# A change to a kernel

A Trainium2 kernel in Tile. Each change is traced through the code before it is run; then its result is given, and at the end why.

## The inputs

From the reference program:

~~~python
D_MODEL = 1024
BATCH = 1
SEQ = 256
DEPTH = 1
POOL_WIDTH = D_MODEL // 2
POOL_WINDOWS = (2, 4, 8, 16)
POOL_GROUPS = len(POOL_WINDOWS)
POOL_GROUP_DIM = POOL_WIDTH // POOL_GROUPS
HEAD_DIM = 64
ATTN_WIDTH = D_MODEL - POOL_WIDTH
ATTN_HEADS = ATTN_WIDTH // HEAD_DIM
MIX_WIDTH = POOL_WIDTH + ATTN_WIDTH
MOBA_BLOCK = 256
MOBA_TOPK = 3
Q_CHUNK = 128
ROPE_THETA = 10000.0
MEM_LEN = 256
XATTN_HEADS = 4
XATTN_HEAD_DIM = D_MODEL // XATTN_HEADS
D_FF = 2816
CONV_WIDTH = 3
EPS = 1e-6
kernel_name = 'hybrid_pool_moba_xattn_convffn'
_drawn_inputs = setup_inputs
def setup_inputs(seed: int = 0) -> dict:
    key = jax.random.key(seed)
    ks = jax.random.split(key, 24)
    f32 = jnp.float32
    def nrm(k, shape, scale):
        return jax.random.normal(k, shape, f32) * scale
    def gain(k, shape):
        return 1.0 + 0.1 * jax.random.normal(k, shape, f32)
    L = DEPTH
    return {
        'x': jax.random.normal(ks[0], (BATCH, SEQ, D_MODEL), f32),
        'mem': jax.random.normal(ks[1], (BATCH, MEM_LEN, D_MODEL), f32),
        'norm_mix_g': gain(ks[2], (L, D_MODEL)),
        'w_in': nrm(ks[3], (L, D_MODEL, POOL_WIDTH + 3 * ATTN_WIDTH), D_MODEL ** -0.5),
        'pool_w': nrm(ks[4], (L, POOL_GROUPS, POOL_GROUP_DIM, POOL_GROUP_DIM), POOL_GROUP_DIM ** -0.5),
        'pool_scale': gain(ks[5], (L, POOL_WIDTH)),
        'q_norm_g': gain(ks[6], (L, HEAD_DIM)),
        'k_norm_g': gain(ks[7], (L, HEAD_DIM)),
        'w_out': nrm(ks[8], (L, MIX_WIDTH, D_MODEL), MIX_WIDTH ** -0.5),
        'norm_xattn_g': gain(ks[9], (L, D_MODEL)),
        'norm_mem_g': gain(ks[10], (L, D_MODEL)),
        'w_xq': nrm(ks[11], (L, D_MODEL, D_MODEL), D_MODEL ** -0.5),
        'w_xkv': nrm(ks[12], (L, D_MODEL, 2 * D_MODEL), D_MODEL ** -0.5),
        'xq_norm_g': gain(ks[13], (L, XATTN_HEAD_DIM)),
        'xk_norm_g': gain(ks[14], (L, XATTN_HEAD_DIM)),
        'w_xo': nrm(ks[15], (L, D_MODEL, D_MODEL), D_MODEL ** -0.5),
        'norm_ffn_g': gain(ks[16], (L, D_MODEL)),
        'w_up': nrm(ks[17], (L, D_MODEL, 2 * D_FF), D_MODEL ** -0.5),
        'conv_w': nrm(ks[18], (L, CONV_WIDTH, 2 * D_FF), CONV_WIDTH ** -0.5),
        'conv_b': nrm(ks[19], (L, 2 * D_FF), 0.01),
        'w_down': nrm(ks[20], (L, D_FF, D_MODEL), D_FF ** -0.5),
    }
def setup_inputs(seed=0):
    import zlib
    import numpy as np
    out = dict(_drawn_inputs(seed))
    spreads = {}
    factors = {'q_norm_g': 4.457,
     'k_norm_g': 4.672,
     'norm_xattn_g': 5.819,
     'norm_mem_g': 4.079,
     'xq_norm_g': 5.522,
     'xk_norm_g': 5.912,
     'conv_b': 28.457,
     'norm_ffn_g': 2.77}
    for name, (base, spread) in spreads.items():
        noise = np.random.default_rng([zlib.crc32(name.encode()), seed]).standard_normal(out[name].shape)
        drawn = base * np.exp(spread * noise) if base else spread * noise
        out[name] = __import__('jax').numpy.asarray(drawn.astype(out[name].dtype))
    for name, factor in factors.items():
        out[name] = (out[name] * factor).astype(out[name].dtype)
    return out
~~~

## The kernel

This version passes the check below.

~~~python
from contextlib import ExitStack
import numpy as np
import concourse.bass as bass
import concourse.tile as tile
from concourse import mybir
from concourse._compat import with_exitstack
F32 = mybir.dt.float32
F32R = mybir.dt.float32r
I32 = mybir.dt.int32
AF = mybir.ActivationFunctionType
ALU = mybir.AluOpType
AX = mybir.AxisListType
P = 128
D = 1024
S = 256
KT = D // P
TT = S // P
DFF = 2816
NFF = DFF // P
HEADS = 8
HD = 64
XH = 4
XD = 256
WINDOWS = (2, 4, 8, 16)
EPS = 1e-6
UNIT = 1024
NEG = -float(2.0 ** 100)
LOOK = 4
LOOKS = [4, 4, 4, 4, 2, 3, 4, 2, 4, 4, 4, 1]
HOLD = [3, 1, 0]
RAW = 3
MISC = 8
FIRST = 4
WAIT_MEAN = [0]
WAIT_STAT = [2, 14, 8, 0, 0, 30]
WAIT_ROPE = [6, 6, 0]
WAIT_QK = [12, 14, 11, 25, 0, 2]
WAIT_V = [2, 10]
WAIT_MEM = [2, 2]
WAIT_SCORE = [5, 4, 0, 9, 1, 6]
WAIT_ATTN = [2, 6, 0]
WAIT_POOL = [1, 6, 0, 7, 1, 5, 2, 2, 1]
WAIT_KEY = [0, 8, 7, 2, 0, 13, 5]
WAIT_R1 = [6]
WAIT_X = [3, 0, 0, 0, 10, 0, 6, 13, 8]
WAIT_VALUE = [32]
WAIT_R2 = [6, 6, 1, 0, 1]
WAIT_LOW = [2]
WAIT_UP = [6, 4, 5, 7, 9, 8]
WAIT_LAST = [0, 1, 2, 1, 2, 1]
N_LAST = 3
SCALED = 3
WARM = 8
C_GMIX, C_X = 0, KT
FIRST_X = [0] + [C_X + k * S for k in (1, 2, 4, 8)]
FIRST_W = [0, 512, 1024, 1536, 2048]
C_GMEM, C_GX, C_GFFN = (C_X + KT * S + 8 * i for i in range(3))
C_GXQ = C_GFFN + KT
C_GXK, C_PS = C_GXQ + 2, C_GXQ + 4
C_CW = C_PS + 4
C_CB = C_CW + 3 * 2 * NFF
C_SCAL = C_CB + 2 * NFF
T_ID, T_MASK = 0, 128
T_COS, T_SIN = 384, 512
T_GQ, T_GQS, T_GK, T_GKS = 640, 704, 768, 832
T_CNT = 896
T_COLS = 960
@with_exitstack
def block_kernel(ctx: ExitStack, tc: tile.TileContext, wpack: bass.AP, xpack: bass.AP, scal: bass.AP,
                 memT: bass.AP, table: bass.AP, out: bass.AP):
    nc = tc.nc
    pe, act, dve, pool = nc.tensor, nc.scalar, nc.vector, nc.gpsimd
    const = ctx.enter_context(tc.tile_pool(name="const", bufs=1))
    wring = ctx.enter_context(tc.tile_pool(name="wring", bufs=1))
    pairs = ctx.enter_context(tc.tile_pool(name="pairs", bufs=4))
    temps = ctx.enter_context(tc.tile_pool(name="temps", bufs=1))
    small = ctx.enter_context(tc.tile_pool(name="small", bufs=1))
    psum = ctx.enter_context(tc.tile_pool(name="psum", bufs=1, space=bass.MemoryType.PSUM))
    ctx.enter_context(tc.manual_schedule())
    turn = [0]
    def bank():
        turn[0] += 1
        return psum.tile([P, 512], F32, name=f"bank{turn[0]}", tag="bank", bufs=8)
    def t2(name, dtype=F32):
        return temps.tile([P, 512], dtype, name=name, tag="t2", bufs=19)
    def t1(name):
        return temps.tile([P, S], F32, name=name, tag="t1", bufs=8)
    def pair(name, cols=KT * S):
        return pairs.tile([P, 2 * cols], F32R, name=name, tag="pair", bufs=4)
    def sm(name, n, dtype=F32):
        return small.tile([P, n], dtype, name=name)
    jobs = []
    def go(gen):
        job = [gen, True]
        jobs.append(job)
        step(job)
        return job
    def step(job):
        if next(job[0], jobs) is jobs:
            job[1] = False
    def tick():
        for job in list(jobs):
            if job[1]:
                step(job)
            if not job[1]:
                jobs.remove(job)
    def finish(*which):
        while any(job[1] for job in which):
            tick()
    def wait(n):
        for _ in range(n):
            yield
    def after(*which):
        while any(job[1] for job in which):
            yield
    sc = const.tile([P, C_SCAL], F32, name="sc")
    resid = sc[:, C_X:C_X + KT * S].rearrange("p (k s) -> p k s", k=KT)
    tab = const.tile([P, T_COLS], F32, name="tab")
    raw = {}
    split = {}
    n_units = wpack.shape[0] * 2
    next_load = [0]
    next_split = [0]
    look = [LOOKS[0]]
    def block(flat, lo, hi):
        return flat[P * lo:P * hi].rearrange("(p n) -> p n", p=P)
    def load_chunk(c, cuts=(0, 2 * UNIT), queue=nc.sync):
        raw[c] = wring.tile([P, 2 * UNIT], F32, name=f"raw{c}", tag="raw", bufs=RAW)
        for lo, hi in zip(cuts, cuts[1:]):
            load_part(c, lo, hi, queue)
        next_load[0] = c + 1
    def load_part(c, lo, hi, queue=nc.sync):
        src = wpack[c, :, lo:hi]
        if c == 0:
            src = block(wpack[c].rearrange("p n -> (p n)"), lo, hi)
        queue.dma_start(raw[c][:, lo:hi], src)
    def loads_to(c):
        while next_load[0] <= min(c, n_units // 2 - 1):
            load_chunk(next_load[0])
            if next_load[0] in side_loads:
                side_loads[next_load[0]]()
    misc = {}
    maskr = const.tile([P, 6 * P], F32R, name="maskr")
    maskr6 = maskr.rearrange("p (a s) -> p a s", a=6)
    def unit(u):
        c, i = divmod(u, 2)
        return raw[c][:, i * UNIT:(i + 1) * UNIT]
    def split_h(u, r=slice(0, UNIT), copy=act.copy):
        if u // 2 == MISC:
            for j in range(2 * (u % 2), 2 * (u % 2) + 2):
                misc[j] = maskr[:, 2 * P:] if j == 2 else t2(f"misc{j}", F32R)
                act.copy(misc[j], unit(u)[:, 512 * (j % 2):512 * (j % 2) + 512])
            return
        if u not in split:
            split[u] = [wring.tile([P, UNIT], F32R, name=f"wh{u}", tag="wh", bufs=LOOK + 3), None]
        copy(split[u][0][:, r], unit(u)[:, r])
    def split_l(u, r=slice(0, UNIT)):
        if u // 2 == MISC:
            if u % 2 == 1:
                misc["l"] = t2("misc_l", F32R)
                dve.tensor_tensor(misc["l"], unit(u)[:, 512:], misc[3].bitcast(F32), op=ALU.subtract)
            return
        if split[u][1] is None:
            split[u][1] = wring.tile([P, UNIT], F32R, name=f"wl{u}", tag="wl", bufs=LOOK + 2)
        h, l = split[u]
        dve.tensor_tensor(l[:, r], unit(u)[:, r], h[:, r].bitcast(F32), op=ALU.subtract)
    def need(u):
        while next_split[0] <= min(u + look[0] + 1, n_units):
            v = next_split[0]
            if v < n_units:
                loads_to(v // 2 + RAW - 1)
                split_h(v)
            if v > FIRST:
                split_l(v - 1)
            next_split[0] += 1
        return split.get(u)
    cnt = [0]
    def rsqrt(x, n, quick=False):
        cnt[0] += 1
        y, t = sm(f"rs{cnt[0]}y", n), sm(f"rs{cnt[0]}t", n)
        dve.tensor_scalar(y.bitcast(I32), x.bitcast(I32), -0.5, float(0x5F3759DF), op0=ALU.mult, op1=ALU.add)
        for _ in range(3):
            if quick:
                dve.tensor_tensor(t, y, y, op=ALU.mult)
                dve.scalar_tensor_tensor(t, t, -0.5, x, op0=ALU.mult, op1=ALU.mult)
                dve.scalar_tensor_tensor(y, t, 1.5, y, op0=ALU.add, op1=ALU.mult)
                continue
            pool.tensor_tensor(t, y, y, op=ALU.mult)
            pool.tensor_tensor(t, t, x, op=ALU.mult)
            pool.tensor_scalar(t, t, -0.5, 1.5, op0=ALU.mult, op1=ALU.add)
            pool.tensor_tensor(y, t, y, op=ALU.mult)
        return y
    def head_scale(name, ss, n, width, small_eps):
        x = sm(name, TT * n)
        for tt in range(TT):
            c = slice(tt * n, (tt + 1) * n)
            dve.tensor_scalar(x[:, c], ss[:, c], 1.0 / width, col(small_eps, tt), op0=ALU.mult, op1=ALU.add)
        return rsqrt(x, TT * n)
    def part_h(h, src, scale=None):
        if scale is None:
            act.copy(h, src)
        else:
            act.activation(h, src, AF.Copy, scale=scale)
    def part_l(l, src, h, scale=None):
        if scale is None:
            dve.tensor_tensor(l, src, h.bitcast(F32), op=ALU.subtract)
        else:
            dve.scalar_tensor_tensor(l, src, scale, h.bitcast(F32), op0=ALU.mult, op1=ALU.subtract)
    def evac_split(h, l, src, scale=None):
        part_h(h, src, scale)
        part_l(l, src, h, scale)
    def three(o, stat, mov, start, stop):
        pe.matmul(o, stat[0], mov[0], start=start, stop=False)
        pe.matmul(o, stat[0], mov[1], start=False, stop=False)
        pe.matmul(o, stat[1], mov[0], start=False, stop=stop)
    def halves_of(t):
        return [t[:, 0:S], t[:, S:]]
    def both(b, stat, mov, start, stop):
        n = mov.shape[1] // 2
        if start:
            pe.matmul(b, stat[0], mov, start=True, stop=False)
            pe.matmul(b[:, 0:n], stat[1], mov[:, 0:n], start=False, stop=False)
        else:
            pe.matmul(b[:, 0:n], stat[1], mov[:, 0:n], start=False, stop=False)
            pe.matmul(b, stat[0], mov, start=False, stop=stop)
    def col(t, c):
        return t[:, c:c + 1]
    def tiles(t, *dims):
        names = " ".join("abc"[:len(dims) - 1])
        sizes = dict(zip("abc", dims[:-1]))
        v = t.rearrange(f"p ({names} z s) -> p z {names} s", z=2, **sizes)
        return v[:, 0], v[:, 1], t.rearrange(f"p ({names} w) -> p {names} w", **sizes)
    rows = {}
    def row_mean(acc, name):
        b = bank()
        for tt in range(TT):
            pe.matmul(b[:, tt:tt + 1], acc[:, tt * P:(tt + 1) * P], ones, start=True, stop=True)
        yield from wait(WAIT_MEAN[0])
        v = sm("v" + name, TT)
        dve.tensor_scalar(v, b[:, 0:TT], 1.0 / D, EPS, op0=ALU.mult, op1=ALU.add)
        return v
    def times_eps(v, name):
        e = sm("e" + name, TT)
        pool.tensor_scalar(e, v, EPS, None, op0=ALU.mult)
        return e
    def row_stat(name, src, behind=None):
        yield from wait(WAIT_STAT[3 if name == "x" else 4])
        acc = t1("acc" + name)
        for k in range(KT):
            if k == 0:
                act.activation(acc, src(k), AF.Square)
            else:
                sq = t1(f"sq{name}{k}")
                act.activation(sq, src(k), AF.Square)
                pool.tensor_tensor(acc, sq, acc, op=ALU.add)
            yield from wait(WAIT_STAT[0])
        if behind:
            behind()
        yield from wait(WAIT_STAT[1])
        v = yield from row_mean(acc, name)
        rows["e" + name] = times_eps(v, name)
        yield from wait(WAIT_STAT[2 if name == "x" else 5])
        rows[name] = rsqrt(v, TT)
    def load_mem():
        rows["mT"] = [t2(f"mraw{i}") for i in range(4)]
        for i in range(4):
            nc.sync.dma_start(rows["mT"][i], memT[:, 512 * i:512 * (i + 1)])
    def mem_tile(k):
        return rows["mT"][k // 2][:, (k % 2) * S:(k % 2 + 1) * S]
    side_loads = {5: load_mem}
    def load_x(lo, hi):
        r = slice(C_X + lo * S if lo else 0, C_X + hi * S)
        nc.sync.dma_start(sc[:, r], block(xpack, r.start, r.stop))
    ones = const.tile([P, 1], F32, name="ones")
    dve.memset(ones, 1.0)
    idle = const.tile([P, P], F32, name="idle")
    dve.memset(idle, 0.0)
    warm = bank()
    for _ in range(WARM):
        pe.matmul(warm[:, 0:P], idle, idle, start=True, stop=True)
    load_x(0, 1)
    load_chunk(0, (0, 512), nc.scalar)
    load_part(0, 512, 1024, nc.scalar)
    load_x(1, 2)
    load_part(0, 1024, 1536)
    load_x(2, 4)
    load_part(0, 1536, 2048)
    load_x(4, 8)
    load_chunk(1, (0, 1024, 2048))
    load_chunk(2, (0, 1024, 2048))
    nc.sync.dma_start(tab, table)
    nc.sync.dma_start(sc[:, C_GMEM:], scal)
    xgv = tiles(pair("xg"), KT, S)
    def first_splits():
        for k in range(KT):
            r = slice(k % 2 * 512, k % 2 * 512 + 512)
            part_h(xgv[0][:, k], resid[:, k], col(sc, C_GMIX + k))
            split_h(k // 2, r, dve.tensor_copy if k == 0 else act.copy)
            part_l(xgv[1][:, k], resid[:, k], xgv[0][:, k], col(sc, C_GMIX + k))
            split_l(k // 2, r)
        next_split[0] = FIRST
    first_splits()
    def a_chunk(u0, actv, bk):
        for k in range(KT):
            w = need(u0 + k // 2)
            wv = [t[:, (k % 2) * 512:(k % 2) * 512 + 512] for t in w]
            a = [[t[:, k, tt * P:(tt + 1) * P] for t in actv[:2]] for tt in range(TT)]
            for tt in range(TT):
                pe.matmul(bk[tt], a[tt][0], wv[0], start=k == 0, stop=False)
            for tt in range(TT):
                pe.matmul(bk[tt], a[tt][1], wv[0], start=False, stop=False)
            tick()
            for tt in range(TT):
                pe.matmul(bk[tt], a[tt][0], wv[1], start=False, stop=k == KT - 1)
            tick()
    ident = tab[:, T_ID:T_ID + P]
    identr = const.tile([P, P], F32R, name="identr")
    rope_t = {}
    ggx = sm("ggx", 2)
    def rope_table(n, g, gs):
        t = const.tile([P, 2, TT, HD], F32, name="rope" + n)
        for j, (c, gg) in enumerate(((T_COS, g), (T_SIN, gs))):
            pool.tensor_tensor(t[:, j], tab[:, c:c + 2 * HD].rearrange("p (t d) -> p t d", t=TT),
                               tab[:, None, gg:gg + HD].to_broadcast([P, TT, HD]), op=ALU.mult)
        rope_t[n] = t
    def late_constants():
        act.copy(identr, ident)
        act.copy(maskr[:, 0:2 * P], tab[:, T_MASK:T_MASK + 2 * P])
        pool.tensor_tensor(ggx, sc[:, C_GXQ:C_GXQ + 2], sc[:, C_GXK:C_GXK + 2], op=ALU.mult)
    ssq = {n: sm("ss" + n, TT * HEADS) for n in "qk"}
    roped = {}
    qkT = {}
    sp, sneg = sm("sp", TT * HEADS), sm("sneg", TT * HEADS)
    def rope(n, tt, b):
        m1, m2, sq = t2(f"m1{n}{tt}"), t2(f"m2{n}{tt}"), t2(f"sq{n}{tt}")
        b4 = b.rearrange("p (h g d) -> p h g d", h=HEADS, g=2)
        m24 = m2.rearrange("p (h g d) -> p h g d", h=HEADS, g=2)
        tv = rope_t[n][:, 1, tt].rearrange("p (g d) -> p g d", g=2)
        t1b = rope_t[n][:, 0, tt][:, None, :].to_broadcast([P, HEADS, HD])
        act.activation(sq, b, AF.Square)
        dve.tensor_tensor(m1.rearrange("p (h d) -> p h d", h=HEADS), b.rearrange("p (h d) -> p h d", h=HEADS),
                          t1b, op=ALU.mult)
        yield
        for g in range(2):
            dve.tensor_tensor(m24[:, :, g], b4[:, :, 1 - g],
                              tv[:, g][:, None, :].to_broadcast([P, HEADS, HD // 2]), op=ALU.mult)
        yield
        dve.tensor_reduce(ssq[n][:, tt * HEADS:(tt + 1) * HEADS], sq.rearrange("p (h d) -> p h d", h=HEADS),
                          axis=AX.X, op=ALU.add)
        dve.tensor_tensor(m1, m1, m2, op=ALU.add)
        roped[n, tt] = m1
        yield
    def qk_job(n, bks):
        halves = [rope(n, tt, bks[tt]) for tt in range(TT)]
        for stage in range(3):
            for half in halves:
                next(half)
            yield from wait(WAIT_ROPE[stage])
        while "ex" not in rows:
            yield
        s = head_scale("h" + n, ssq[n], HEADS, HD, rows["ex"])
        if n == "q":
            pool.tensor_scalar(sp, s, HD ** -0.5, None, op0=ALU.mult)
            pool.tensor_scalar(sneg, s, -(HD ** -0.5), None, op0=ALU.mult)
        else:
            yield from wait(WAIT_QK[2])
            for tt in range(TT):
                sv = s[:, tt * HEADS:(tt + 1) * HEADS]
                kr = roped["k", tt].rearrange("p (h d) -> p h d", h=HEADS)
                dve.tensor_tensor(kr, kr, sv[:, :, None].to_broadcast([P, HEADS, HD]), op=ALU.mult)
        yield from wait(WAIT_QK[0 if n == "q" else 1])
        qkT[n] = qk[:, j_of[n] * 4 * S:(j_of[n] + 1) * 4 * S].rearrange("p (j s) -> p j s", j=4)
        bts = []
        for tt in range(TT):
            b = bank()
            for j in range(4):
                pe.transpose(b[:, j * P:(j + 1) * P], roped[n, tt][:, j * P:(j + 1) * P], ident)
            bts.append(b.rearrange("p (j s) -> p j s", j=4))
        yield from wait(WAIT_QK[4])
        for tt in range(TT):
            act.copy(qkT[n][:, :, tt * P:(tt + 1) * P], bts[tt])
        yield from wait(WAIT_QK[5])
    qk = pairs.tile([P, KT * S], F32, name="qkT", tag="pair", bufs=4)
    j_of = {"q": 0, "k": 1}
    def stat_job():
        def tables():
            rope_table("k", T_GK, T_GKS)
            rope_table("q", T_GQ, T_GQS)
        yield from row_stat("x", lambda k: resid[:, k], tables)
        late_constants()
    stat_x = go(stat_job())
    bk = [bank(), bank()]
    a_chunk(0, xgv, bk)
    job_k = go(qk_job("k", bk))
    bq = [bank(), bank()]
    look[0] = LOOKS[1]
    a_chunk(4, xgv, bq)
    job_q = go(qk_job("q", bq))
    bv = [bank(), bank()]
    look[0] = LOOKS[2]
    a_chunk(8, xgv, bv)
    vself = [t2(f"v{tt}") for tt in range(TT)]
    def v_job():
        yield from wait(WAIT_V[1])
        for tt in range(TT):
            act.activation(vself[tt], bv[tt], AF.Copy, scale=col(rows["x"], tt))
            yield from wait(WAIT_V[0])
    mgv = None
    def mem_job():
        yield from wait(WAIT_MEM[1])
        for k in range(KT):
            r = mem_tile(k)
            part_h(mgv[0][:, k], r, col(sc, C_GMEM + k))
            yield from wait(WAIT_MEM[0])
            part_l(mgv[1][:, k], r, mgv[0][:, k], col(sc, C_GMEM + k))
    mgv = tiles(pair("mg"), KT, S)
    job_v = go(v_job())
    job_m = go(mem_job())
    stat_m = go(row_stat("m", mem_tile))
    sums, recs, mxs, nbs = (sm(n, TT * HEADS) for n in ("sums", "recs", "mxs", "nbs"))
    pt0 = {}
    pt1 = {}
    def scores(tt, h0):
        n = 4 if tt == 0 else 2
        w = 512 // n
        bs = [bank().rearrange("p (h k) -> p h k", h=n) for _ in range(2)]
        def product(i, r, **flags):
            for j in range(2):
                h = h0 + 2 * i + j
                d = slice(HD * j, HD * (j + 1))
                pe.matmul(bs[j][:, i, r], qkT["q"][d, h // 2, tt * P:(tt + 1) * P], qkT["k"][d, h // 2, r], **flags)
        for b in bs:
            pe.matmul(b[:, :, w - P:], identr, maskr[:, None, P:2 * P].to_broadcast([P, n, P]), start=True, stop=False,
                      skip_group_check=tt == 1)
        if tt == 1:
            for i in range(n):
                product(i, slice(0, P), start=False, stop=False, skip_group_check=True)
        for i in range(n):
            product(i, slice(w - P, w), start=False, stop=i == n - 1, skip_group_check=tt == 1)
        return bs
    def score_job(tt, h0, bb):
        n = 4 if tt == 0 else 2
        yield from wait(WAIT_SCORE[0])
        c = slice(tt * HEADS + h0, tt * HEADS + h0 + 2 * n - 1, 2)
        dve.tensor_reduce(mxs[:, c], bb, axis=AX.X, op=ALU.max)
        dve.tensor_tensor(nbs[:, c], mxs[:, c], sneg[:, c], op=ALU.mult)
        yield from wait(WAIT_SCORE[1])
        p = t2(f"p{tt}{h0}")
        pv = p.rearrange("p (h k) -> p h k", h=n)
        for j in range(n):
            cc = tt * HEADS + h0 + 2 * j
            act.activation(pv[:, j], bb[:, j], AF.Exp, bias=col(nbs, cc), scale=col(sp, cc), accum_out=col(sums, cc))
        yield from wait(WAIT_SCORE[2])
        dve.reciprocal(recs[:, c], sums[:, c])
        for j in range(n):
            dve.tensor_scalar(pv[:, j], pv[:, j], col(recs, tt * HEADS + h0 + 2 * j), None, op0=ALU.mult)
        yield from wait(WAIT_SCORE[3])
        b = bank()
        for j in range(n):
            for ks in range(tt + 1):
                i = j * (tt + 1) + ks
                pe.transpose(b[:, i * P:(i + 1) * P], pv[:, j, ks * P:(ks + 1) * P], ident)
        yield from wait(WAIT_SCORE[4])
        if tt == 0:
            bb = b.rearrange("p (a h q) -> p a h q", a=2, h=2)
            for a in range(2):
                pt0[h0, a] = t2(f"pt0_{h0}{a}")
                act.copy(pt0[h0, a].rearrange("p (h q) -> p h q", h=2)[:, :, 0:P], bb[:, a])
        else:
            bb = b.rearrange("p (h k q) -> p h k q", h=2, k=2)
            act.copy(pt0[h0 % 2, h0 // 4].rearrange("p (h q) -> p h q", h=2)[:, :, P:], bb[:, :, 0])
            if h0 < 4:
                pt1[h0] = t2(f"pt1_{h0}")
            act.copy(pt1[h0 % 2].rearrange("p (h q) -> p h q", h=4)[:, h0 // 4 * 2:h0 // 4 * 2 + 2], bb[:, :, 1])
        yield from wait(WAIT_SCORE[5])
    cat = []
    def attn_job():
        yield from after(job_q, job_k)
        js = []
        for tt, h0 in ((0, 0), (1, 0), (1, 4)):
            bs = scores(tt, h0)
            for i in range(2):
                js.append(go(score_job(tt, h0 + i, bs[i])))
                yield from wait(WAIT_ATTN[i])
        yield from after(job_v, *js)
        for j in range(4):
            b = bank()
            for part in range(3):
                for i in range(2):
                    h = 2 * j + i
                    o = b[HD * i:HD * (i + 1), 0:S]
                    v = [t[:, h * HD:(h + 1) * HD] for t in vself]
                    p0 = pt0[i, j // 2][:, j % 2 * S:(j % 2 + 1) * S]
                    if part == 0:
                        pe.matmul(o[:, :P], v[0], p0[:, :P], start=True, stop=True)
                    elif part == 1:
                        pe.matmul(o[:, P:], v[0], p0[:, P:], start=True, stop=False)
                    else:
                        pe.matmul(o[:, P:], v[1], pt1[i][:, j * P:(j + 1) * P], start=False, stop=True)
            yield from wait(WAIT_ATTN[2])
            evac_split(cat[0][:, 4 + j], cat[1][:, 4 + j], b[:, 0:S])
    job_attn = go(attn_job())
    bu = [bank(), bank()]
    look[0] = LOOKS[3]
    a_chunk(12, xgv, bu)
    cat = tiles(pair("cat"), KT, S)
    def pool_job():
        yield from wait(WAIT_POOL[8])
        rct = [t2(f"rct{i}") for i in range(2)]
        for g, w in enumerate(WINDOWS):
            r = rct[g // 2][:, g % 2 * S:(g % 2 + 1) * S]
            pool.memset(r[:, 16:], 1.0 / w)
            pool.tensor_copy(r[:, 0:16], tab[:, T_CNT + 16 * g:T_CNT + 16 * g + 16])
        us = []
        for tt in range(TT):
            us.append((t2(f"uh{tt}", F32R), t2(f"ul{tt}", F32R)))
            part_h(us[tt][0], bu[tt], col(rows["x"], tt))
        yield from wait(WAIT_POOL[0])
        for tt in range(TT):
            part_l(us[tt][1], bu[tt], us[tt][0], col(rows["x"], tt))
        yield from wait(WAIT_POOL[1])
        bp = []
        for g2 in range(2):
            b = bank()
            for i in range(2):
                g = 2 * g2 + i
                o = b[:, i * S:(i + 1) * S].rearrange("p (a s) -> p a s", a=2)
                c = slice(g * P, (g + 1) * P)
                b0 = misc[g2][:, i * S:(i + 1) * S].rearrange("p (a s) -> p a s", a=2)
                b1 = maskr6[:, 0:g + 3:g + 2]
                pe.matmul(o, us[0][0][:, c], b0, start=True, stop=False)
                pe.matmul(o, us[0][1][:, c], b0, start=False, stop=False)
                pe.matmul(o, us[1][0][:, c], b1, start=False, stop=False)
                pe.matmul(o, us[1][1][:, c], b1, start=False, stop=True)
            yield from wait(WAIT_POOL[2])
            pf, ph, pl = t2(f"pf{g2}"), t2(f"poolh{g2}", F32R), t2(f"pooll{g2}", F32R)
            dve.tensor_tensor(pf, b, rct[g2], op=ALU.mult)
            yield from wait(WAIT_POOL[3])
            act.copy(ph, pf)
            yield from wait(WAIT_POOL[4])
            dve.tensor_tensor(pl, pf, ph.bitcast(F32), op=ALU.subtract)
            bp.append((ph, pl))
        yield from wait(WAIT_POOL[5])
        for g2 in range(2):
            b = bank()
            for i in range(2):
                g = 2 * g2 + i
                w = [misc[3][:, g * P:(g + 1) * P], misc["l"][:, g * P:(g + 1) * P]]
                three(b[:, i * S:(i + 1) * S], w, [t[:, i * S:(i + 1) * S] for t in bp[g2]], True, True)
            yield from wait(WAIT_POOL[6])
            for i in range(2):
                g = 2 * g2 + i
                evac_split(cat[0][:, g], cat[1][:, g], b[:, i * S:(i + 1) * S], col(sc, C_PS + g))
        yield from wait(WAIT_POOL[7])
    job_pool = go(pool_job())
    kn = {}
    kxv = None
    ssk = [sm(f"ssk{c}", TT * 2) for c in range(2)]
    def key_job(c, bks):
        while "em" not in rows:
            yield
        yield from wait(WAIT_KEY[6])
        for mt in range(TT):
            kn[c, mt] = t2(f"kn{c}{mt}")
            for i in range(2):
                act.activation(kn[c, mt][:, i * XD:(i + 1) * XD], bks[mt][:, i * XD:(i + 1) * XD], AF.Square,
                               accum_out=col(ssk[c], 2 * mt + i))
        yield from wait(WAIT_KEY[0])
        y = head_scale(f"hm{c}", ssk[c], 2, XD, rows["em"])
        yield from wait(WAIT_KEY[1])
        for mt in range(TT):
            for i in range(2):
                r = slice(i * XD, (i + 1) * XD)
                dve.tensor_scalar(kn[c, mt][:, r], bks[mt][:, r], col(y, 2 * mt + i), None, op0=ALU.mult)
            yield from wait(WAIT_KEY[2])
        for i in range(2):
            h = 2 * c + i
            yield from wait(WAIT_KEY[3])
            b = bank()
            for dd in range(2):
                for mt in range(TT):
                    pe.transpose(b[:, (dd * 2 + mt) * P:(dd * 2 + mt + 1) * P],
                                 kn[c, mt][:, i * XD + dd * P:i * XD + (dd + 1) * P], ident)
            bb = b.rearrange("p (d s) -> p d s", d=2)
            yield from wait(WAIT_KEY[4])
            part_h(kxv[0][:, 2 * h:2 * h + 2], bb)
            yield from wait(WAIT_KEY[5])
            part_l(kxv[1][:, 2 * h:2 * h + 2], bb, kxv[0][:, 2 * h:2 * h + 2])
    finish(job_m)
    bk0 = [bank(), bank()]
    look[0] = LOOKS[4]
    a_chunk(18, mgv, bk0)
    finish(job_k)
    kxv = tiles(pair("kx"), KT, S)
    job_key0 = go(key_job(0, bk0))
    bk1 = [bank(), bank()]
    look[0] = LOOKS[5]
    a_chunk(22, mgv, bk1)
    job_key = go(key_job(1, bk1))
    finish(job_attn, job_pool)
    halves = [0]
    def b_tile(u0, f, blocks, b, mov):
        product = both if b.shape[1] > S else three
        for k in range(blocks):
            i = f * blocks + k
            w = need(u0 + i // 8)
            wv = [t[:, (i % 8) * P:(i % 8 + 1) * P] for t in w]
            product(b, wv, mov(k), k == 0, k == blocks - 1)
            halves[0] += 1
            if halves[0] % 2 == 0 and k < blocks - 1:
                tick()
    def resid_stage(u0, actv, gain, name, phase, held):
        hv = tiles(pair(name), KT, S)
        acc = t1(name + "_acc")
        def empty(f, b):
            for z in range(2):
                dve.tensor_tensor(resid[:, f], b[:, z * S:(z + 1) * S], resid[:, f], op=ALU.add)
            g = col(sc, gain + f)
            part_h(hv[0][:, f], resid[:, f], g)
            if f == 0:
                act.activation(acc, resid[:, f], AF.Square)
            else:
                sq = t1(f"{name}_sq{f}")
                act.activation(sq, resid[:, f], AF.Square)
                pool.tensor_tensor(acc, sq, acc, op=ALU.add)
            if f < KT - 1:
                yield from wait(WAIT_LOW[0])
            part_l(hv[1][:, f], resid[:, f], hv[0][:, f], g)
        for f in range(KT):
            b = bank()
            look[0] = HOLD[2] if f >= KT - HOLD[held] else LOOKS[phase]
            b_tile(u0, f, KT, b, lambda k: actv[2][:, k])
            go(empty(f, b))
            tick()
        look[0] = LOOKS[phase + 1]
        return hv, acc
    h1, acc1 = resid_stage(26, cat, C_GX, "h1", 6, 0)
    xqv = tiles(pair("xq"), KT, S)
    sqp = {}
    r1 = []
    ptv = []
    def r1_job():
        yield from wait(WAIT_R1[0])
        r1.append(times_eps((yield from row_mean(acc1, "1")), "1"))
    job_r1 = []
    def x_job(hp):
        hs = (2 * hp, 2 * hp + 1)
        yield from after(job_key0, job_key, *job_r1)
        bs = [bank() for _ in range(TT)]
        for tt in range(TT):
            for i, h in enumerate(hs):
                o = bs[tt][:, i * XD:(i + 1) * XD]
                for dd in range(2):
                    q = [t[:, 2 * h + dd, tt * P:(tt + 1) * P] for t in xqv[:2]]
                    three(o, q, [t[:, 2 * h + dd] for t in kxv[:2]], dd == 0, dd == 1)
            if tt == 0:
                b = bank()
                for t in range(TT):
                    for i, h in enumerate(hs):
                        pe.matmul(b[:, 2 * t + i:2 * t + i + 1], sqp[h][:, t * P:(t + 1) * P], ones, start=True,
                                  stop=True)
            yield from wait(WAIT_X[0])
            if tt == 0:
                s2 = head_scale(f"hx{hp}", b, 2, XD, r1[0])
                pool.tensor_scalar(s2, s2, XD ** -0.5, None, op0=ALU.mult)
        pvs = []
        mx, nb, sums2, rec = (sm(f"{n}{hp}", 2 * TT) for n in ("xmx", "xnb", "xsum", "xrec"))
        for tt in range(TT):
            bb = bs[tt].rearrange("p (h k) -> p h k", h=2)
            c = slice(2 * tt, 2 * tt + 2)
            dve.tensor_reduce(mx[:, c], bb, axis=AX.X, op=ALU.max)
            dve.scalar_tensor_tensor(nb[:, c], mx[:, c], -1.0, s2[:, c], op0=ALU.mult, op1=ALU.mult)
            yield from wait(WAIT_X[1])
            pv = t2(f"xp{hp}{tt}").rearrange("p (h k) -> p h k", h=2)
            for j in range(2):
                cc = 2 * tt + j
                act.activation(pv[:, j], bb[:, j], AF.Exp, bias=col(nb, cc), scale=col(s2, cc),
                               accum_out=col(sums2, cc))
            pvs.append(pv)
        yield from wait(WAIT_X[2])
        for tt in range(TT):
            c = slice(2 * tt, 2 * tt + 2)
            dve.reciprocal(rec[:, c], sums2[:, c])
            for j in range(2):
                dve.tensor_scalar(pvs[tt][:, j], pvs[tt][:, j], col(rec, 2 * tt + j), None, op0=ALU.mult)
            yield from wait(WAIT_X[3])
        yield from wait(WAIT_X[4])
        if not ptv:
            ptv.extend(tiles(pair("xpt"), XH, TT, S))
        for j, h in enumerate(hs):
            b = bank()
            bb = b.rearrange("p (m q) -> p m q", m=TT)
            for mt in range(TT):
                for tt in range(TT):
                    pe.transpose(bb[:, mt, tt * P:(tt + 1) * P], pvs[tt][:, j, mt * P:(mt + 1) * P], ident)
            yield from wait(WAIT_X[5])
            part_h(ptv[0][:, h], bb)
            yield from wait(WAIT_X[6])
            part_l(ptv[1][:, h], bb, ptv[0][:, h])
        yield from wait(WAIT_X[7])
    def xq_empty(f, b):
        q = t1(f"xq{f}")
        act.copy(q, b[:, S:])
        dve.tensor_tensor(q, b[:, 0:S], q, op=ALU.add)
        g = col(ggx, f % 2)
        part_h(xqv[0][:, f], q, g)
        sq = t1(f"xsq{f}")
        act.activation(sq, q, AF.Square)
        if f % 2 == 0:
            sqp[f // 2] = sq
        else:
            pool.tensor_tensor(sqp[f // 2], sq, sqp[f // 2], op=ALU.add)
        if f < KT - 1:
            yield from wait(WAIT_LOW[0])
        part_l(xqv[1][:, f], q, xqv[0][:, f], g)
    jobs_x = []
    for f in range(KT):
        b = bank()
        b_tile(34, f, KT, b, lambda k: h1[2][:, k])
        if f == 0:
            job_r1.append(go(r1_job()))
        go(xq_empty(f, b))
        tick()
        if f % 4 == 3:
            def x_start(hp):
                yield from wait(WAIT_X[8])
                yield from x_job(hp)
            jobs_x.append(go(x_start(f // 4)))
    vxv = None
    def value_job(c, bks):
        for mt in range(TT):
            o = [t[:, mt, c * 512:(c + 1) * 512] for t in vxv[:2]]
            part_h(o[0], bks[mt], col(rows["m"], mt))
            part_l(o[1], bks[mt], o[0], col(rows["m"], mt))
        yield from wait(WAIT_VALUE[0])
    bv0 = [bank(), bank()]
    look[0] = LOOKS[8]
    a_chunk(42, mgv, bv0)
    vxv = tiles(pair("vx"), TT, XH * XD)
    go(value_job(0, bv0))
    bv1 = [bank(), bank()]
    a_chunk(46, mgv, bv1)
    oxv = tiles(pair("ox"), KT, S)
    finish(*jobs_x)
    go(value_job(1, bv1))
    for h in range(XH):
        b = bank()
        for dd in range(2):
            o = b[:, dd * S:(dd + 1) * S]
            for mt in range(TT):
                v = [t[:, mt, h * XD + dd * P:h * XD + (dd + 1) * P] for t in vxv[:2]]
                three(o, v, [t[:, h, mt] for t in ptv[:2]], mt == 0, mt == TT - 1)
        evac_split(oxv[0][:, 2 * h:2 * h + 2], oxv[1][:, 2 * h:2 * h + 2], b.rearrange("p (d s) -> p d s", d=2))
    h2, acc2 = resid_stage(50, oxv, C_GFFN, "h2", 9, 1)
    r2b = const.tile([P, S], F32, name="r2b")
    hs2 = None
    r2_ready = []
    acts = []
    def r2_job():
        yield from wait(WAIT_R2[0])
        v2 = yield from row_mean(acc2, "2")
        r2 = rsqrt(v2, TT, True)
        yield from wait(WAIT_R2[1])
        b = bank()
        for tt in range(TT):
            pe.matmul(b[:, tt * P:(tt + 1) * P], col(r2, tt).to_broadcast([P, P]), ident, start=True, stop=True)
        yield from wait(WAIT_R2[2])
        dve.tensor_copy(r2b, b[:, 0:S])
        r2_ready.append(True)
        yield from wait(WAIT_R2[3])
        ts = []
        for j in range(KT // 2):
            ts.append(t2(f"hs{j}").rearrange("p (k s) -> p k s", k=2))
            for k in range(2):
                dve.scalar_tensor_tensor(ts[j][:, k], resid[:, 2 * j + k], col(sc, C_GFFN + 2 * j + k), r2b,
                                         op0=ALU.mult, op1=ALU.mult)
            part_h(hs2[0][:, 2 * j:2 * j + 2], ts[j])
        yield from wait(WAIT_R2[4])
        for j in range(KT // 2):
            part_l(hs2[1][:, 2 * j:2 * j + 2], ts[j], hs2[0][:, 2 * j:2 * j + 2])
    def up_half(o, b):
        act.copy(o, b[:, S:])
        yield from wait(WAIT_LOW[0])
        dve.tensor_tensor(o, b[:, 0:S], o, op=ALU.add)
    def up_job(i, src, scaled):
        pause = WAIT_LAST if i >= NFF - N_LAST else WAIT_UP
        yield from wait(WAIT_LOW[0])
        if not scaled:
            while not r2_ready:
                yield
            src2 = src.rearrange("p (g s) -> p g s", g=2)
            dve.tensor_tensor(src2, src2, r2b[:, None, :].to_broadcast([P, 2, S]), op=ALU.mult)
        y = t2(f"y{i}")
        for g in range(2):
            f = i + g * NFF
            act.activation(y[:, g * S:(g + 1) * S], src[:, g * S:(g + 1) * S], AF.Identity, bias=col(sc, C_CB + f),
                           scale=col(sc, C_CW + 2 * 2 * NFF + f))
        yield from wait(pause[1])
        for j in (1, 2):
            for g in range(2):
                f = i + g * NFF
                uu, yy = src[:, g * S:(g + 1) * S], y[:, g * S:(g + 1) * S]
                dve.scalar_tensor_tensor(yy[:, j:], uu[:, :S - j], col(sc, C_CW + (2 - j) * 2 * NFF + f), yy[:, j:],
                                         op0=ALU.mult, op1=ALU.add)
        yield from wait(pause[2])
        sg = t2(f"sg{i}")
        act.activation(sg[:, 0:S], y[:, 0:S], AF.Silu)
        yield from wait(pause[3])
        dve.tensor_tensor(sg[:, S:], sg[:, 0:S], y[:, S:], op=ALU.mult)
        yield from wait(pause[4])
        h, l = (t[:, i % 8] for t in acts[i // 8][:2])
        part_h(h, sg[:, S:])
        yield from wait(pause[5])
        part_l(l, sg[:, S:], h)
    job_r2 = []
    jobs_up = []
    look[0] = LOOKS[10]
    for i in range(NFF):
        up = t2(f"up{i}")
        if i == 0:
            hs2 = tiles(pair("hs2"), KT, S)
            job_r2.append(go(r2_job()))
        scaled = i >= SCALED
        hv = hs2 if scaled else h2
        if i == SCALED:
            finish(job_r2[0])
        for g in range(2):
            b = bank()
            b_tile(58, 2 * i + g, KT, b, lambda k: hv[2][:, k])
            go(up_half(up[:, g * S:(g + 1) * S], b))
            if g == 0:
                tick()
        if i % 8 == 0:
            acts.append(tiles(pair(f"act{i // 8}"), KT, S))
        jobs_up.append(go(up_job(i, up, scaled)))
        tick()
    def act_tile(k):
        finish(jobs_up[k])
        return acts[k // 8][2][:, k % 8]
    look[0] = LOOKS[11]
    for f in range(KT):
        last = f == KT - 1
        b = bank()[:, 0:S] if last else bank()
        b_tile(102, f, NFF, b, (lambda k: halves_of(act_tile(k))) if last else act_tile)
        o = t2(f"o{f}")[:, 0:S]
        for z, add in enumerate((resid[:, f], o)[:1 if last else 2]):
            dve.tensor_tensor(o, b[:, z * S:(z + 1) * S], add, op=ALU.add)
        nc.sync.dma_start(out[:, f], o)
def _tiles(w):
    k, f = w.shape
    return w.reshape(k // P, P, f // P, P).transpose(2, 0, 1, 3)
def _pack(inputs, band):
    g = {n: np.asarray(inputs[n])[0] for n in ("w_in", "w_xkv", "w_out", "w_xq", "w_xo", "w_up", "w_down", "pool_w")}
    def rows(w):
        return w.reshape(KT, P, -1).transpose(1, 0, 2).reshape(P, -1)
    def cols(w):
        return _tiles(w).transpose(2, 0, 1, 3).reshape(P, -1)
    wi, kv = g["w_in"], g["w_xkv"]
    up = g["w_up"].reshape(D, 2, NFF, P).transpose(0, 2, 1, 3).reshape(D, 2 * DFF)
    parts = [rows(wi[:, 512 * i:512 * (i + 1)]) for i in (2, 1, 3, 0)]
    parts.append(np.concatenate([band, g["pool_w"].transpose(1, 0, 2).reshape(P, 512)], axis=1))
    parts += [rows(kv[:, 512 * i:512 * (i + 1)]) for i in (0, 1)]
    parts += [cols(g["w_out"]), cols(g["w_xq"])]
    parts += [rows(kv[:, 512 * i:512 * (i + 1)]) for i in (2, 3)]
    parts += [cols(g["w_xo"]), cols(up), cols(g["w_down"])]
    w = np.concatenate(parts, axis=1)
    w = np.ascontiguousarray(w.reshape(P, -1, 2 * UNIT).transpose(1, 0, 2))
    w[0] = _blocks(w[0], FIRST_W).reshape(P, -1)
    return w
def _blocks(a, cuts):
    return np.concatenate([a[:, lo:hi].reshape(-1) for lo, hi in zip(cuts, cuts[1:])])
def _shape_constants():
    t = np.arange(S)
    half = HD // 2
    inv = np.float32(10000.0) ** (-np.arange(half, dtype=np.float32) / np.float32(half))
    ang = t.astype(np.float32)[:, None] * inv[None, :].astype(np.float32)
    cos, sin = np.cos(ang).astype(np.float32), np.sin(ang).astype(np.float32)
    cos2 = np.concatenate([cos, cos], 1).reshape(TT, P, HD).transpose(1, 0, 2).reshape(P, -1)
    sin2 = np.concatenate([-sin, sin], 1).reshape(TT, P, HD).transpose(1, 0, 2).reshape(P, -1)
    mask = np.where(np.arange(P)[None, :] <= np.arange(P)[:, None], 0.0, NEG).astype(np.float32)
    fixed = np.concatenate([np.eye(P, dtype=np.float32), np.zeros((P, P), np.float32), mask, cos2, sin2], 1)
    b0, b1, rc = [], [], []
    for w in WINDOWS:
        n = np.minimum(t + 1, w)
        m = ((t[:, None] <= t[None, :]) & (t[:, None] > t[None, :] - w)).astype(np.float32)
        m[t, t] -= n
        b0.append(m[:P])
        b1.append(m[P:, P:])
        rc.append((np.float32(1.0) / n.astype(np.float32)))
    band = np.concatenate(b0 + b1, 1).astype(np.float32)
    rcnt = np.broadcast_to(np.concatenate([r[:16] for r in rc])[None, :], (P, 64)).astype(np.float32)
    return fixed.astype(np.float32), band, rcnt
def kernel(**inputs):
    import concourse.bacc as _bacc
    from concourse.bass_utils import run_bass_kernel_spmd as _run
    a = {n: np.asarray(v) for n, v in inputs.items()}
    fixed, band, rcnt = _shape_constants()
    def part(v):
        return v.reshape(-1, P).T
    def lay(v):
        return v[0].T.reshape(KT, P, S).transpose(1, 0, 2).reshape(P, KT * S)
    x = np.concatenate([part(a["norm_mix_g"][0]), lay(a["x"])], 1)
    scal = np.concatenate(
        [part(a[n][0]) for n in ("norm_mem_g", "norm_xattn_g", "norm_ffn_g", "xq_norm_g", "xk_norm_g", "pool_scale")]
        + [part(a["conv_w"][0, j]) for j in range(3)] + [part(a["conv_b"][0])], 1)
    def row(v):
        return np.broadcast_to(v[None, :], (P, HD))
    def swap(v):
        return np.concatenate([v[HD // 2:], v[:HD // 2]])
    gq, gk = a["q_norm_g"][0], a["k_norm_g"][0]
    table = np.concatenate([fixed, row(gq), row(swap(gq)), row(gk), row(swap(gk)), rcnt], 1)
    arrays = {
        "wpack": _pack(a, band), "xpack": _blocks(x, FIRST_X), "scal": scal, "memT": lay(a["mem"]), "table": table,
    }
    arrays = {n: np.ascontiguousarray(v) for n, v in arrays.items()}
    nc = _bacc.Bacc("TRN2", target_bir_lowering=False, num_devices=1)
    args = [nc.dram_tensor(n, v.shape, mybir.dt.from_np(v.dtype), kind="ExternalInput").ap() for n, v in arrays.items()]
    args.append(nc.dram_tensor("out", (P, KT, S), F32, kind="ExternalOutput").ap())
    with tile.TileContext(nc) as tc:
        block_kernel(tc, *args)
    r = _run(nc, [arrays], core_ids=[0])
    got = r.results[0]["out"]
    return np.ascontiguousarray(got.transpose(2, 1, 0).reshape(1, S, D))
~~~

## The check

Each version is built for the chip and then run in the instruction-level simulator with its race detector on. The run must end, and the outputs must be finite and agree with the reference within bounds. A version can fail by a data race, a semaphore race, a deadlock, NaN or inf, wrong values, a read of memory that it has not written, or a refusal by the build. The simulator fills memory that was never written with NaN and refuses most reads of bytes that still belong to an earlier tile. Tile gives a tile its slot at its first write; tiles of one tag take their slots in the order in which the code first writes them, while other ready work may be reordered; a deadlock over slots is found when the kernel is built. The race detector takes semaphore waits and drains, with what follows from them, as order. Queue order serves between TensorE's matmuls and transposes, except in the row-tile case below; on another engine it does not order a compute instruction's write after an earlier compute instruction's read, whatever the distance. It also counts as data races, when nothing orders them, two engines on one PSUM bank and 32-partition quadrant, reads included; two matmuls from different row tiles of one tiling mode into one bank and quadrant; and two Pool instructions in which different Q7 cores both read or both write the same 16 partitions, the cores being counted from each operand's start partition. A wait on an engine's compute instruction covers its earlier compute instructions. Most reads of SBUF or PSUM bytes last written under another tensor's name are refused, padding included.

## Change 1, to the kernel above

~~~diff
--- before.py
+++ after.py
@@ -34,12 +34,12 @@
 WAIT_MEAN = [0]
 WAIT_STAT = [2, 14, 8, 0, 0, 30]
 WAIT_ROPE = [6, 6, 0]
-WAIT_QK = [12, 14, 11, 25, 0, 2]
+WAIT_QK = [16, 14, 11, 25, 0, 2]
 WAIT_V = [2, 10]
 WAIT_MEM = [2, 2]
-WAIT_SCORE = [5, 4, 0, 9, 1, 6]
-WAIT_ATTN = [2, 6, 0]
-WAIT_POOL = [1, 6, 0, 7, 1, 5, 2, 2, 1]
+WAIT_SCORE = [3, 2, 2, 7, 1, 6]
+WAIT_ATTN = [2, 8, 0]
+WAIT_POOL = [1, 12, 0, 4, 1, 5, 2, 2, 1]
 WAIT_KEY = [0, 8, 7, 2, 0, 13, 5]
 WAIT_R1 = [6]
 WAIT_X = [3, 0, 0, 0, 10, 0, 6, 13, 8]
@@ -420,24 +420,30 @@
     sums, recs, mxs, nbs = (sm(n, TT * HEADS) for n in ("sums", "recs", "mxs", "nbs"))
     pt0 = {}
     pt1 = {}
-    def scores(tt, h0):
-        n = 4 if tt == 0 else 2
-        w = 512 // n
-        bs = [bank().rearrange("p (h k) -> p h k", h=n) for _ in range(2)]
-        def product(i, r, **flags):
-            for j in range(2):
-                h = h0 + 2 * i + j
-                d = slice(HD * j, HD * (j + 1))
-                pe.matmul(bs[j][:, i, r], qkT["q"][d, h // 2, tt * P:(tt + 1) * P], qkT["k"][d, h // 2, r], **flags)
-        for b in bs:
-            pe.matmul(b[:, :, w - P:], identr, maskr[:, None, P:2 * P].to_broadcast([P, n, P]), start=True, stop=False,
-                      skip_group_check=tt == 1)
-        if tt == 1:
+    def scores(groups):
+        out = []
+        for tt, h0 in groups:
+            n = 4 if tt == 0 else 2
+            out.append([bank().rearrange("p (h k) -> p h k", h=n) for _ in range(2)])
+        for (tt, h0), bs in zip(groups, out):
+            for b in bs:
+                n, w = b.shape[1], b.shape[2]
+                pe.matmul(b[:, :, w - P:], identr, maskr[:, None, P:2 * P].to_broadcast([P, n, P]), start=True,
+                          stop=False, skip_group_check=tt == 1)
+        for (tt, h0), bs in zip(groups, out):
+            n, w = bs[0].shape[1], bs[0].shape[2]
+            def product(i, r, **flags):
+                for j in range(2):
+                    h = h0 + 2 * i + j
+                    d = slice(HD * j, HD * (j + 1))
+                    pe.matmul(bs[j][:, i, r], qkT["q"][d, h // 2, tt * P:(tt + 1) * P], qkT["k"][d, h // 2, r],
+                              **flags)
+            if tt == 1:
+                for i in range(n):
+                    product(i, slice(0, P), start=False, stop=False, skip_group_check=True)
             for i in range(n):
-                product(i, slice(0, P), start=False, stop=False, skip_group_check=True)
-        for i in range(n):
-            product(i, slice(w - P, w), start=False, stop=i == n - 1, skip_group_check=tt == 1)
-        return bs
+                product(i, slice(w - P, w), start=False, stop=i == n - 1, skip_group_check=tt == 1)
+        return out
     def score_job(tt, h0, bb):
         n = 4 if tt == 0 else 2
         yield from wait(WAIT_SCORE[0])
@@ -476,12 +482,13 @@
     cat = []
     def attn_job():
         yield from after(job_q, job_k)
+        yield from wait(WAIT_ATTN[1])
         js = []
-        for tt, h0 in ((0, 0), (1, 0), (1, 4)):
-            bs = scores(tt, h0)
+        groups = ((0, 0), (1, 0), (1, 4))
+        for (tt, h0), bs in zip(groups, scores(groups)):
             for i in range(2):
                 js.append(go(score_job(tt, h0 + i, bs[i])))
-                yield from wait(WAIT_ATTN[i])
+                yield from wait(WAIT_ATTN[0])
         yield from after(job_v, *js)
         for j in range(4):
             b = bank()
~~~

### Trace

1. The diff, hunk by hunk.
   - Constants: `WAIT_QK[0]` 12→16, `WAIT_SCORE` becomes [3, 2, 2, 7, 1, 6], `WAIT_ATTN[1]` 6→8, `WAIT_POOL[1]` 12 and `[3]` 4. These alter only the order in which instructions are traced, hence lifetimes in tags `bank` (8), `t2` (19) and `pair` (4).
   - `scores(groups)`: allocates all six score banks, issues six mask matmuls, then all products.
   - `attn_job`: waits 8 ticks after `job_q`/`job_k`, calls `scores` once, then starts a score job every 2 ticks.

2. Names and shapes. `b.shape[1], b.shape[2]` on the rearranged bank gives (4, 128) for tt=0 and (2, 256) for tt=1, equal to the old `n` and `512 // n`. `product` closes over `bs`, `h0`, `tt`, but is called within the iteration that defines it, so late binding does no harm. `zip(groups, scores(groups))` returns pairs in order, and `bs[i]` still matches `h0 + i`.

3. Are the accumulation flags still right? Each mask matmul has `start=True` on its own bank. The Trainium skill's PSUM page says first_mm clears bits over the bank holding the output and the quadrants written, and no others, so the other five masks do no damage. For tt=0 the mask covers all 512 columns and products add. For tt=1 it covers columns 128:256 of each head; the 0:128 products find clear bits and overwrite, and the rest add. The values are unchanged.

4. Could row tiles collide? `d = slice(HD * j, HD * (j + 1))` puts j=0 on rows 0–63 and j=1 on rows 64–127, and the output is `bs[j]`. One bank thus sees one 64-row tile only, plus the full 128-row mask. Moving products of different groups next to each other keeps the banks distinct. No conflict arises there.

5. Six banks at once: is there a slot for each? Ticks are counted from `go(stat_job())`; each `a_chunk` gives 16.
   - `job_q` starts at 32: rope stages at 32, 38, 44; "ex" was set at 30; 16 more gives transposes and copies at 60; done at 62.
   - `job_k` starts at 16: scale at 30, +11 = 41, +14 = 55, done 57.
   - `attn_job` sees both done at 62; 8 waits bring `scores` to 70.
   - `bv` is read at 58 and 60. `a_chunk(12)` ends at 64; `pool_job` reads `bu` at 65 and 66.
   - `mem_job`, started at 48, ends at 66, so `finish(job_m)` runs two ticks and `a_chunk(18)` opens `bk0` at 66.

   At 70 the live banks are `bk0` (2) plus six: exactly 8. All readers of `bu`, `bv` and the q/k transpose banks are already traced, so the slots can come free.

6. What asks for a ninth? Score jobs start at 70, 72, 74, 76, 78, 80; each reads its bank last at the exp, +5: 75, 77, 79, 81, 83, 85. `stat_m` wants its bank at 48+16+14 = 78 and reads it in the same step. `pool_job` wants one at 66+12 = 78, also read in the same step. Two score banks were released by then. `bk1` opens at 82 with `bk0` and two score banks live: 6 in all. Transposes from 84 hold a bank for one tick. A strictly rotating reuse would make the 78 request land on `bk0`; but slots come from whatever is free, so a free one serves. No bank deadlock.

7. The `t2` tag, 19 slots, with exps now closer together. At 78, before the pool step: misc0, misc1, misc3, misc_l, vself 2, rct 2, uh/ul 4, p 2 = 14. The step's last uses release misc0 and rct0; pf0 brings 13. Exps at 79 and 81: 15. ph0 at 82: 16. pl0 at 83: 17. Then pf0, the four us tiles, misc1 and rct1 end; pf1 enters: 11; the fifth p makes 12.

8. Does the later stretch overflow? 84: first p leaves, 11. 85: two pt0 and the sixth p, 14. 86: second p leaves, 13. 87: ph1 (16+1 = 83+4), two more pt0, and `key_job` (started 82, +5) writes kn two: 18. At 88 `pool_job` precedes the score jobs in `jobs`, so pl1 is written before the third p leaves. The list: misc3, misc_l, vself 2, ph0, pl0, pf1, ph1, pl1, p 4, pt0 4, kn 2 = 19. It fits exactly.

   The parenthesis in this step should read simply 83+4 = 87 for ph1. After 88, pf1 and one p leave: 17. pt1 at 89 and 91 alternate with p leaving at 90 and 92, peaking at 18. At 93 ph0 and pl0 go.

9. Later stretch. Score job six ends at 80+3+2+2+7+1+6 = 101; `attn_job` resumes at 102 and frees vself, pt0 and pt1. `key_job(1)` writes its kn at 98+5 = 103, after that. `pool_job` ends at 99. The stage after `finish(job_attn, job_pool)` starts with no new holder.

10. The `pair` tag: xg is last read by 64, qkT at 70, mg stays, cat is first written at 95, kx at 111. The first four take slots, and h1 and kx can use xg's and qkT's. `cat` is assigned at 64, well before the attention evacuation at 102.

11. Data order. `maskr` and `identr` are copied when `stat_job` ends (38), before 70. `sp`, `sneg` come from the q branch at 44. `sums`, `recs` columns are read after their own job's exps. Shorter waits only move trace positions; Tile still derives the semaphores from accesses. PSUM readers of score banks follow the last matmul of that bank through such waits.

12. Weighing. Values, flags and row tiles are unchanged. The riskiest access is the write of pl1 at tick 88, the nineteenth live `t2`, together with the eighth bank at tick 70. The first is closed by `bufs=19` and the counted list; the second by the `part_l` reads of `bu` traced at 66, before `scores`. Both limits are reached but not passed, so the forecast is a pass, with the residual risk being a slot deadlock from a miscounted tick.

Verdict before the run: it passes the check (chance of passing: 86 in 100).

### Result

The version passed the check.

## Why change 1 passed

A near version deadlocked:

~~~text
DeadlockException: Deadlock detected!
Tile raw14_788 (needed by I-789, InstDMACopy from kernel.py::136) is waiting for a slot of tag 'raw' of pool 'wring' (bufs=3); all of that tag's slots are held by raw11_547, raw12_627, raw13_692.
Tile bank23_766 (needed by I-767, InstMatmult from kernel.py::237) is waiting for a slot of tag 'bank' of pool 'psum' (bufs=8); all of that tag's slots are held by bank15_674, bank16_675, bank17_708, bank18_709, bank19_710, bank20_711, bank21_712, bank22_713.
If the tiles on a line above must be live at the same time, raise bufs= for their tag or give some of them another tag.
  line 926, in kernel: with tile.TileContext(nc) as tc:
~~~

From that version to this one:

~~~diff
--- before.py
+++ after.py
@@ -38,6 +38,6 @@
 WAIT_V = [2, 10]
 WAIT_MEM = [2, 2]
-WAIT_SCORE = [3, 4, 2, 7, 1, 6]
-WAIT_ATTN = [1, 11, 0]
+WAIT_SCORE = [3, 2, 2, 7, 1, 6]
+WAIT_ATTN = [2, 8, 0]
 WAIT_POOL = [1, 12, 0, 4, 1, 5, 2, 2, 1]
 WAIT_KEY = [0, 8, 7, 2, 0, 13, 5]
~~~

The deciding place is the bank request at tick 78. From tick 66 `bk0` holds two of the eight `bank` slots until `key_job` reads it at 95 and 102. `scores` takes the other six at 70. At 78 `row_mean` for "m" asks for a ninth bank (48 + 16 + 14). It gets one because the first two `act.activation(pv[:, j], bb[:, j], AF.Exp` groups, the last readers of their banks, are traced at 75 and 77 (70 + 3 + 2, then two ticks later).

The near version shows the failure. With `WAIT_ATTN = [1, 11, 0]` the scores are issued at 62 + 11 = 73, and with `WAIT_SCORE = [3, 4, 2, 7, 1, 6]` the first exponential comes at 73 + 3 + 4 = 80. At 78 no bank is free. By `bank()` call order bank15 and bank16 are `bk0`, bank17 to bank22 are the scores, and bank23 is the `row_mean` bank; these are the holders and the waiter printed. The stalled raw14 is likely a consequence, since I-789 is numbered after I-767.

The deciding rule is the message's: a tile waits while all slots of its tag are held. The code supplies `bufs=8` and the trace order.

On a chip. No chip run of this version is shown, and a pass in the simulator leaves that open.

The trace in hindsight. The forecast was right. Step 6 decided it: "Two score banks were released by then", recounted as exponentials at 75 and 77 before the request at 78. Step 8 has one false equation, "16+1 = 83+4": the left side is 17 and the tick is 87, which the step itself corrects. The other recounted ticks hold, among them 62, 66, 70, 78, 88 and 101, and the nineteen `t2` tiles at 88. Step 12 ranks the eighth bank at 70 as riskiest beside `pl1`, whereas the near version's ninth request at 78 is the one that broke. Step 6's "slots come from whatever is free" rested on builder behaviour, and the pass settles that for this schedule.

To carry over. When a change batches several PSUM allocations ahead of their readers, list every other bank request traced before the last of those readers, and check that live banks plus that request fit `bufs`.
